# A change to a kernel

A Trainium2 kernel in raw Bass. Each change is traced through the code before it is run; then its result is given, and at the end why.

## The inputs

From the reference program:

~~~python
D_MODEL = 1024
BATCH = 1
SEQ = 256
DEPTH = 2
N_A = DEPTH // 2
N_B = DEPTH - N_A
N_DENSE = (DEPTH + 1) // 2
N_MOE = DEPTH // 2
GLA_HEADS = 4
GLA_DK = D_MODEL // 2 // GLA_HEADS
GLA_DV = D_MODEL // GLA_HEADS
GLA_QK = GLA_HEADS * GLA_DK
GLA_V = GLA_HEADS * GLA_DV
GLA_GATE_RANK = 16
GLA_GATE_NORM = 16.0
GLA_CHUNK = 64
GLA_IN = 2 * GLA_QK + GLA_V + GLA_GATE_RANK + GLA_V
SB_HEADS = 8
SB_HEAD_DIM = D_MODEL // SB_HEADS
SB_BLOCK = 128
FFN_DIM = 2816
N_EXPERTS = 8
TOP_K = 2
EXPERT_DIM = 3584
RMS_EPS = 1e-6
CTX_LEN = 256
GRID_W = 64
N_EVEN = (DEPTH + 1) // 2
N_ODD = DEPTH // 2
A_GROUPS = 4
A_GROUP_DIM = 128
A_WIDTH = A_GROUPS * A_GROUP_DIM
A_CHUNK = 128
B_HEADS = 4
B_HEAD_DIM = 128
B_WIDTH = B_HEADS * B_HEAD_DIM
B_CONV = 3
GDN_CHUNK = 64
AB_SPLITS = (A_WIDTH, 2 * A_WIDTH, 2 * A_WIDTH + 3 * B_WIDTH, 2 * A_WIDTH + 4 * B_WIDTH,
             2 * A_WIDTH + 4 * B_WIDTH + 2 * B_HEADS)
AB_IN = 2 * A_WIDTH + 4 * B_WIDTH + 4 * B_HEADS
C_HEADS = 8
def setup_inputs(seed=0):
    out = dict(first_inputs(seed))
    for name, value in second_inputs(seed + 1).items():
        if name != "x":
            out[name + "_2"] = value
    return out
def setup_inputs(seed=0):
    import zlib
    import numpy as np
    out = dict(_drawn_inputs(seed))
    spreads = {}
    factors = {'ada_b_2': 2.747,
     'norm1_g_2': 4.412,
     'norm2_g_2': 3.21,
     'a_ln_g_2': 8.0,
     'a_ln_b_2': 24.552,
     'b_norm_g_2': 8.0,
     'mla_q_norm_g_2': 8.0,
     'mla_kv_norm_g_2': 8.0,
     'final_g_2': 8.034}
    for name, (base, spread) in spreads.items():
        noise = np.random.default_rng([zlib.crc32(name.encode()), seed]).standard_normal(out[name].shape)
        drawn = base * np.exp(spread * noise) if base else spread * noise
        out[name] = __import__('jax').numpy.asarray(drawn.astype(out[name].dtype))
    for name, factor in factors.items():
        out[name] = (out[name] * factor).astype(out[name].dtype)
    return out
~~~

## The kernel

This version passes the check below. Parts that the changes do not touch are left out, as marked.

~~~python
from contextlib import ExitStack
import numpy as np
import concourse.bass as bass
from concourse import mybir
F32 = mybir.dt.float32
U32 = mybir.dt.uint32
ALU = mybir.AluOpType
ACT = mybir.ActivationFunctionType
AXX = mybir.AxisListType.X
P = 128
D = 1024
KT = D // P
# ... lines 13 to 18 left out
SBH = 8
# ... lines 20 to 26 left out
GH = 4
# ... lines 28 to 35 left out
class Done:
    def __init__(self, sem, chain):
        self.sem, self.n, self.chain = sem, 0, chain
    def by(self, ins):
        ins.then_inc(self.sem, 1)
        self.n += 1
        self.chain[-1][self] = self.n
        return self.n
def build(nc, stream, params, where, out):
# ... lines 45 to 47 left out
    with ExitStack() as ctx:
# ... lines 49 to 61 left out
        ps = ctx.enter_context(nc.psum_tensor("ps", [P, 8, 512], F32))
# ... lines 63 to 67 left out
        chain = [{}]
        tile_used = Done(sem("tile_used"), chain)
        pe_done = Done(sem("pe_done"), chain)
        act_done = Done(sem("act_done"), chain)
        dve_done = Done(sem("dve_done"), chain)
        pool_done = Done(sem("pool_done"), chain)
# ... lines 74 to 90 left out
        def c(name, a=0, b=None):
            off, n = where[name]
            return par[:, off + a:off + (n if b is None else b)]
        cur = [0]
        def reset(at=0):
# ... lines 96 to 107 left out
        block = ctx.enter_context(nc.Block())
        @block.sync
        def _(sp):
            first = where["first"]
            sp.dma_start(par[:, 0:first], params[:, 0:first]).then_inc(params_in, 16)
            for t in range(RING):
                sp.dma_start(ring[:, t, :], stream[t]).then_inc(landed[t], 16)
            sp.dma_start(par[:, first:width], params[:, first:width]).then_inc(rest_in, 16)
# ... lines 116 to 165 left out
        def norm_T_steps(x, outs, tok0, scratch, bank0=0, at=0, keep=False):
            for t in range(TT):
                @block.scalar
                def _(act):
                    after_all(act)
                    link(act, act_done, nc.scalar.activation(scratch[:, t, :], x[:, t, :], ACT.Square,
                                                             accum_out=small[:, at + t:at + t + 1]))
            yield
            @block.vector
            def _(dve):
                dve.wait_ge(act_done.sem, act_done.n)
                link(dve, dve_done, nc.vector.tensor_scalar(small[:, at + 2:at + 4], small[:, at:at + 2], 1.0 / D, EPS,
                                                            ALU.mult, ALU.add))
            @block.gpsimd
            def _(pool):
                pool.wait_ge(dve_done.sem, dve_done.n)
                inverse_root(pool, small[:, at + 4:at + 6], small[:, at + 2:at + 4])
            yield
            for t in range(TT):
                @block.vector
                def _(dve):
                    dve.wait_ge(pool_done.sem, pool_done.n)
                    o, i_ = (scratch[:, t, :], x[:, t, :]) if keep else (scratch[:, t, 0:P], ident)
# ... lines 189 to 204 left out
                for q in range(2):
                    b = bank0 + (2 * t + q) % 3
                    @(block.vector, block.scalar)[q]
                    def _(eng):
                        eng.wait_ge(pe_done.sem, pe_done.n - 1 + q)
                        for dst, gain, shift in outs:
                            for j in range(4):
                                k = 4 * q + j
                                o, i_ = dst[:, k, tok0 + t * P:tok0 + t * P + P], ps[:, b, j * P:j * P + P]
# ... lines 214 to 233 left out
            def _(pe):
                after_all(pe)
        SQUARES, SPREADS, ROOTS = 128, 136, 140
        def wait_marks(eng, marks):
            for d, n in marks:
                eng.wait_ge(d.sem, n)
# ... lines 240 to 250 left out
        def out_stage(src, ktiles, ntt, x, outs_of, diag, gate=None, hidden_ready=None, kept=None, last_rows=None,
# ... lines 252 to 256 left out
            if gate:
                layer, which, streams, rows, scr = gate
# ... lines 259 to 261 left out
            def products(n, t, first):
# ... lines 263 to 265 left out
                def _(pe):
                    wait_marks(pe, marks)
                    claim(pe, b)
                    for k in range(ktiles):
                        at = first + k // kper
                        if t == 0 and k % kper == 0:
                            pe.wait_ge(landed[at % RING], 16 * (at // RING + 1))
# ... lines 273 to 298 left out
            def add(n, t, summed, rows_known):
# ... lines 300 to 312 left out
                def _(act):
                    act.wait_ge(dve_done.sem, dve_done.n)
                    at = SQUARES + 2 * t + n
# ... lines 316 to 330 left out
                def _(pool):
                    pool.wait_ge(dve_done.sem, dve_done.n)
                    inverse_root(pool, small[:, r:r + 1], small[:, v:v + 1])
            def scale(t):
                r = small[:, ROOTS + t:ROOTS + t + 1]
                @block.vector
                def _(dve):
                    dve.wait_ge(pool_done.sem, pool_done.n)
                    o, i_ = (diag[:, t, :], ident) if kept is None else (kept[:, t, :], x(t))
                    dve_done.by(nc.vector.tensor_scalar(o, i_, r, float(D) ** 0.5, ALU.mult, ALU.mult))
# ... lines 341 to 358 left out
            def fill(t, marks):
                for b, q in zip(turned[t], range(2)):
                    @(block.vector, block.scalar)[q]
                    def _(eng):
                        eng.wait_ge(pe_done.sem, marks[q])
                        for dst, gain, shift in outs_of(t):
                            for j in range(4):
                                k = 4 * q + j
                                o, i_ = dst[:, k, t * P:t * P + P], ps[:, b, j * P:j * P + P]
# ... lines 368 to 383 left out
                    def _(dve):
                        dve.wait_ge(pool_done.sem, pool_done.n)
                        dve_done.by(nc.vector.scalar_tensor_tensor(x(t)[:, cols], x(t)[:, cols], r, last_rows[:, cols],
                                                                   ALU.mult, ALU.mult))
# ... lines 388 to 390 left out
            for n in range(2):
                first = tile_used.n
# ... lines 393 to 414 left out
        def _(act):
            for t in range(TT):
                act.dma_start(h[:, t, :], out["x"][t * P:t * P + P, :]).then_inc(x_in, 16)
        @block.gpsimd
        def _(pool):
            pool_done.by(nc.gpsimd.memset(half_pow, -0.5))
        for eng in (block.tensor, block.scalar, block.vector, block.gpsimd):
            @eng
            def _(e):
                e.wait_ge(params_in, 16)
                e.wait_ge(x_in, 16 * TT)
# ... lines 426 to 428 left out
        def _(dve):
            dve_done.by(nc.vector.memset(cond, 0.0))
        @block.scalar
        def _(act):
            act.wait_ge(dve_done.sem, dve_done.n)
            link(act, act_done, nc.scalar.activation(cond[:, :, 0:2], c("cond").rearrange("p (k n) -> p k n", k=KT),
                                                     ACT.Silu))
# ... lines 436 to 463 left out
                def _(dve):
                    after_all(dve)
                    dve_done.by(nc.vector.tensor_copy(arow[:, n % 2, :], ps[:, 7, 0:256]))
                yield
            @block.tensor
            def _(pe):
                after_all(pe)
                spread(pe, groups - 1)
            @block.vector
            def _(dve):
                after_all(dve)
                dve_done.by(nc.vector.tensor_tensor(ada_flat[:, 0:16 * groups], ps[:, 6, 0:16 * groups],
                                                    c("ada_b", 0, 16 * groups), ALU.add))
# ... lines 477 to 479 left out
            def _(dve):
                after_all(dve)
                link(dve, dve_done, nc.vector.tensor_scalar(small[:, a:b_], small[:, a:b_], 1.0 / n, EPS,
                                                            ALU.mult, ALU.add))
            @block.gpsimd
            def _(pool):
                after_all(pool)
                inverse_root(pool, small[:, a + 16:b_ + 16], small[:, a:b_])
# ... lines 488 to 533 left out
            def _(pool):
                pool_done.by(nc.gpsimd.memset(aT, 0.0))
# ... lines 536 to 545 left out
            def _(dve):
                after_all(dve)
                dve_done.by(nc.vector.tensor_copy(glr[0:16, :], ps[0:16, 0, 0:SEQ]))
# ... lines 549 to 567 left out
            def _(dve):
                after_all(dve)
                dve_done.by(nc.vector.scalar_tensor_tensor(la, ps[:, 1:3, :], 0.0, tmp, ALU.min, ALU.subtract))
# ... lines 571 to 598 left out
            def _(act):
                after_all(act)
                link(act, act_done, nc.scalar.activation(expe, expe, ACT.Exp))
                link(act, act_done, nc.scalar.activation(de, bend, ACT.Exp))
# ... lines 603 to 605 left out
            def _(pe):
                after_all(pe)
# ... lines 608 to 615 left out
            def _(pe):
                after_all(pe)
# ... lines 618 to 734 left out
        def _(pool):
            after_all(pool)
            pool_done.by(nc.gpsimd.tensor_copy(later_cond, cond))
# ... lines 738 to 755 left out
            def _(dve):
                dve.wait_ge(tile_used.sem, tile_used.n)
                rows_copied[n] = dve_done.by(nc.vector.tensor_copy(later_rows[:, n % 2, :], ps[:, 3, 0:256]))
# ... lines 759 to 774 left out
            def _(e):
                e.wait_ge(rest_in, 16 * (1 + TT))
# ... lines 777 to 799 left out
            def _(pe):
                begin(pe, 0)
                wait_marks(pe, ready[0])
                up(pe, 0, [slice(0, P)])
# ... lines 804 to 834 left out
        def _(dve):
            dve_done.by(nc.vector.memset(small[:, 480:496], 0.0))
# ... lines 837 to 868 left out
        def _(pool):
            pool.wait_ge(dve_done.sem, dve_done.n)
            inverse_root(pool, small[:, 166:168], small[:, 164:166])
# ... lines 872 to 894 left out
        kT, qT = take(SBH, SEQ), take(SBH, SEQ)
# ... lines 896 to 904 left out
        def _(act):
            nc.scalar.preload_act_table_set("natural_log_exp_and_others")
# ... lines 907 to 917 left out
            def _(pe):
                weights(pe)
                claim(pe, 0)
                part(pe, 0)
            finish()
            @block.tensor
            def _(pe):
                tile_used.by(part(pe, 1))
# ... lines 926 to 928 left out
            def _(dve):
                dve.wait_ge(tile_used.sem, tile_used.n)
                keys_known[n] = dve_done.by(nc.vector.tensor_copy(of_pair(kT, n), ps[:, 0, :]))
                freed[0] = [(dve_done, dve_done.n)]
# ... lines 933 to 1035 left out
        def _(pe):
            pe.wait_ge(dve_done.sem, dve_done.n)
# ... lines 1038 to 1098 left out
        def _(dve):
            dve_done.by(nc.vector.tensor_tensor(wsel[:, :, 0], top[:, :, 1], top[:, :, 0], ALU.subtract))
        @block.scalar
        def _(act):
            act.wait_ge(dve_done.sem, dve_done.n)
            act_done.by(nc.scalar.activation(wsel[:, :, 1], wsel[:, :, 0], ACT.Exp))
# ... lines 1105 to 1111 left out
        def _(dve):
            dve.wait_ge(pe_done.sem, ranks_summed)
            link(dve, dve_done, nc.vector.tensor_copy(rank_count.rearrange("p t n -> p (t n)"), ps[:, 4, 0:24]))
            dve_done.by(pick_of(dve, 0))
        first_picked = dve_done.n
        @block.vector
        def _(dve):
            link(dve, dve_done, nc.vector.tensor_reduce(over[:, 0:1], rank_count[:, TT, :], AXX, ALU.max))
            dve_done.by(nc.vector.tensor_scalar(flag, over[:, 0:1], float(CAP), None, ALU.is_gt))
# ... lines 1121 to 1222 left out
        def ctx_columns(t, q):
            (_, _), (gain, shift) = first_mod
            for j in range(4):
                k = 4 * q + j
                o, i_ = hT[:, k, t * P:t * P + P], ps[:, 6 + q, j * P:j * P + P]
# ... lines 1228 to 1238 left out
        def _(pe):
# ... lines 1240 to 1242 left out
            for e in range(EXPERTS):
                at = e * per
                pe.wait_ge(moe_tokens, e + 1)
                for s in range(nf if e == 0 else 0):
                    pe.wait_ge(landed[slot(at + s)], wait_of(at + s))
# ... lines 1248 to 1312 left out
        def _(act):
            wait_marks(act, routed)
            for e in range(EXPERTS):
                for s in range(nf):
# ... lines 1317 to 1319 left out
                    if e == 0 and s - 1 in ROWS_AT:
                        n = ROWS_AT.index(s - 1)
                        act.wait_ge(moe_rows, n + 2)
                        nc.scalar.activation(place[:, 4 * n + 2:4 * n + 4, :].rearrange("p e t -> p (e t)"), ps[:, 7, :],
                                             ACT.Copy).then_inc(moe_rows_out, 1)
# ... lines 1325 to 1484 left out
        def two_norms(t):
            gain_row = c("final1")
            taken = {}
            for first in (True, False):
                @block.scalar
                def _(act):
                    q = 1 if first else 0
                    act.wait_ge(pe_done.sem, last_spread[t]) if first else act.wait_ge(dve_done.sem, taken[0])
# ... lines 1493 to 1495 left out
                def _(dve):
                    q = 0 if first else 1
                    dve.wait_ge(pe_done.sem, last_spread[t]) if first else dve.wait_ge(act_done.sem, act_done.n - 1)
# ... lines 1499 to 1520 left out
            def _(pool):
                pool.wait_ge(dve_done.sem, dve_done.n)
                inverse_root(pool, r, v)
            @block.vector
            def _(dve):
                dve.wait_ge(pool_done.sem, pool_done.n)
                dve_done.by(nc.vector.tensor_scalar(lat_diag[:, t, :], ident, r[:, 0:1], float(D) ** 0.5,
                                                    ALU.mult, ALU.mult))
            return dve_done.n
        def lat_columns(t, scaled):
            (gain, shift), _ = first_mod
            marks = []
            for q in range(2):
# ... lines 1534 to 1543 left out
                def _(eng):
                    eng.wait_ge(pe_done.sem, pe_done.n)
                    for j in range(4):
                        k = 4 * q + j
                        o, i_ = hT[:, k, SEQ + t * P:SEQ + t * P + P], ps[:, b, j * P:j * P + P]
# ... lines 1549 to 1556 left out
        def first_units(pe, n, tok):
            w = ring[:, (tile_used.n + n) % RING, :].rearrange("p (k n) -> p k n", k=KT)
            for half in range(2):
                for k in range(KT):
                    last = nc.tensor.matmul(ps[:, 4 + 2 * n + half, tok], w[:, k, half * P:half * P + P], hT[:, k, tok],
# ... lines 1562 to 1594 left out
        qT, kT = take(GH, 512), take(GH, 512)
        kt, vt = take(T4, GH * P), take(T4, GH * P)
        gT = take(GH, 512)
        osum = take(T4, GH * P)
# ... lines 1599 to 1602 left out
        W = GH * P
# ... lines 1604 to 1611 left out
        vecs = lambda x: x.unsqueeze(2).to_broadcast([P, GH, P])
        heads = lambda x: x.rearrange("p (h n) -> p h n", h=GH)
        both = lambda m: m.unsqueeze(1).to_broadcast([P, GH, P])
# ... lines 1615 to 1618 left out
        def marks_here():
            return [(d, n) for d, n in chain[-1].items() if n]
        def others(marks):
            return [(d, n) for d, n in marks if d not in (tile_used, pe_done)]
        def adopt(*lists):
            for marks in lists:
                for d, n in marks:
                    chain[-1][d] = max(chain[-1].get(d, 0), n)
        def leave(*banks):
            for b in banks:
                freed[b] = others(marks_here())
                busy.discard(b)
        def some_bank():
            while not set(range(8)) - busy:
# ... lines 1633 to 1635 left out
            adopt(freed[b])
# ... lines 1637 to 1640 left out
        def tile_products(kind, banks):
            halves = []
            w = None
            for half in range(2):
                while banks[half] in busy:
# ... lines 1646 to 1662 left out
        def evacuated(halves, banks, dsts, func, after=()):
            for mark, b, dst in zip(halves, banks, dsts):
                @block.scalar
                def _(act):
                    wait_marks(act, [mark, *after])
                    act_done.by(nc.scalar.activation(dst, ps[:, b, :], func))
                    freed[b] = [(act_done, act_done.n)]
                busy.discard(b)
        def value_rows(banks):
            while busy & set(banks):
# ... lines 1673 to 1700 left out
            values.extend(marks_here())
        def projections():
# ... lines 1703 to 1709 left out
            units_known.extend(marks_here())
            while not {3, 5} <= set(conv_done):
# ... lines 1712 to 1715 left out
            gates_of.extend(marks_here())
        def conv_steps(n, bank, cb):
            while n not in used:
                yield
            adopt([(tile_used, used[n])])
            kind = n // 2
            tap = lambda j, i: c("conv_qkv")[:, j * 12 + 2 * n + i:j * 12 + 2 * n + i + 1]
            full = [(qT, kT, cb)[kind][:, (2 * n + i) % 4 if kind < 2 else i, :] for i in range(2)]
            @block.scalar
            def _(act):
                after_all(act)
                for i in range(2):
                    act_done.by(nc.scalar.activation(cb[:, i, :], ps[:, bank[i], :], ACT.Copy, scale=tap(1, i)))
# ... lines 1729 to 1741 left out
            def _(act):
                after_all(act)
                for i in range(2):
                    act_done.by(nc.scalar.activation(full[i], cb[:, i, :], ACT.Silu))
# ... lines 1746 to 1748 left out
                def _(act):
                    after_all(act)
                    for i in range(2):
                        act_done.by(nc.scalar.activation(cb[:, i, :], full[i], ACT.Square))
# ... lines 1753 to 1765 left out
                def _(dve):
                    after_all(dve)
                    dve_done.by(nc.vector.tensor_scalar(st, ps[:, bank[0], 0:2 * T4], EPS, None, ALU.add))
                @block.gpsimd
                def _(pool):
                    after_all(pool)
                    inverse_root(pool, st, st)
# ... lines 1773 to 1819 left out
            conv_done[n] = marks_here()
# ... lines 1821 to 1824 left out
        def decay_lane():
# ... lines 1826 to 1836 left out
            def _(dve):
                after_all(dve)
                link(dve, dve_done, nc.vector.tensor_copy(abv.rearrange("p t n -> p (t n)"), ps[:, 2, 0:64]))
                dve_done.by(nc.vector.tensor_tensor(lal, abv[:, :, 0:8], bc8(c("dt_bias")), ALU.add))
# ... lines 1841 to 1885 left out
            def _(dve):
                after_all(dve)
                dve_done.by(nc.vector.scalar_tensor_tensor(bgs, egs, -1.0, beta, ALU.mult, ALU.mult))
            yield
            decays.extend(marks_here())
            leave(2)
        def mixed_rows():
            while not values or 1 not in conv_done:
                yield
            adopt(values, conv_done[1])
# ... lines 1896 to 1915 left out
            def _(dve):
                after_all(dve)
                for t in range(T4):
                    last = nc.vector.scalar_tensor_tensor(vn[:, t, :], vn[:, t, :], small[:, 24 + t:25 + t],
                                                          c("ln_g"), ALU.mult, ALU.mult)
# ... lines 1921 to 1923 left out
            def _(dve):
                for t in range(T4):
                    last = nc.vector.tensor_tensor(vn[:, t, :], vn[:, t, :], c("ln_b"), ALU.add)
                dve_done.by(last)
            yield
            while not units_known:
                yield
            adopt(units_known)
            for g in range(4):
                b = yield from some_bank()
                @block.tensor
                def _(pe):
                    after_all(pe)
                    for t in range(T4):
                        last = nc.tensor.matmul(ps[:, b, t * P:t * P + P], vn[:, t, g * P:g * P + P],
                                                c("ws", g * P, g * P + P), start=True, stop=True)
# ... lines 1940 to 1942 left out
                def _(dve):
                    after_all(dve)
                    bsr = c("bs", g * P, g * P + P).unsqueeze(1).to_broadcast([P, T4, P])
# ... lines 1946 to 1951 left out
            spatial.extend(marks_here())
        side_by_side([decay_lane(), projections(), conv_lane((2, 3), (4, 5), gT[:, 0:2, :]),
                      conv_lane((4, 5), (6, 7), gT[:, 2:4, :]), conv_lane((0, 1), (0, 1), osum[:, 0:2, :]), mixed_rows()])
        HB = P // 2
        blocks2 = [slice(0, HB), slice(HB, P)]
        compact = lambda x: x.rearrange("p (h n) -> p h n", h=GH)
        small_both = lambda m: m.unsqueeze(1).to_broadcast([P, GH, HB])
        ident_c = c("ident_c")
        CW = GH * HB
        arrived = {}
        room += [vn[:, t, :] for t in range(T4)]
        order_of = ((0, 1, 2, 3), (1, 0, 3, 2))
        hs_of = lambda n: slice(n * P, n * P + P)
        hc_of = lambda n: slice(n * HB, n * HB + HB)
        class Strand:
            def __init__(self, d):
                self.d = d
                self.pairs = [room.pop(0) for _ in range(2)]
                self.attn = [room.pop(0) for _ in range(2)]
                self.start, self.xt, self.ul, self.full, self.S, self.rows, self.kdec = (room.pop(0) for _ in range(7))
                self.b_level, self.b_prep, self.b_pair, self.b_state = (4 * d + n for n in range(4))
                self.tri = c(f"tri{d}")
                self.src, self.dst = (blocks2[0], blocks2[1]) if d == 0 else (blocks2[1], blocks2[0])
                self.prepared, self.begun, self.inverted, self.crossed, self.solved = [], [], [], [], []
            def level(self, lev):
                return small_both(c(f"lev{self.d}_{lev}"))
# ... lines 1978 to 1983 stand in the diff
            for step, T in enumerate(order_of[x.d]):
                while step >= 2 and len(lane_marks[x.d]) < step - 1 or len(x.begun) < step:
                    yield
                if step >= 2:
                    adopt(lane_marks[x.d][step - 2])
                if step:
                    adopt(x.begun[step - 1])
                tok = slice(T * P, T * P + P)
                pair, at = x.pairs[step % 2], x.attn[step % 2]
                Atc, A6 = pair[:, 0:CW], pair[:, CW:W]
                UM, TM = x.start[:, 0:CW], x.start[:, CW:W]
                gc = gcs[:, T, cols]
                def products(left, right):
                    @block.tensor
                    def _(pe):
                        after_all(pe)
# ... lines 2000 to 2013 stand in the diff
                def _(dve):
                    after_all(dve)
                    for n in range(GH):
                        last = nc.vector.tensor_scalar(at[:, hs_of(n)], ps[:, b, hs_of(n)], gc[:, n:n + 1], 0.0,
                                                       ALU.subtract, ALU.min)
                    dve_done.by(last)
                yield
                products(lambda n: col(beta, T, n).to_broadcast([P, P]), lambda n: ident)
                @block.scalar
                def _(act):
# ... lines 2024 to 2051 stand in the diff
                    after_all(pe)
                    for n in range(GH):
                        for b_ in blocks2:
                            last = nc.tensor.matmul(ps[b_, b, hc_of(n)], UM[b_, hc_of(n)], ident_c[b_, :],
                                                    start=True, stop=True)
                    pe_done.by(last)
                @block.gpsimd
                def _(pool):
                    after_all(pool)
                    pool_done.by(nc.gpsimd.tensor_tensor(heads(at), heads(at), both(x.tri), ALU.mult))
                yield
                @block.scalar
                def _(act):
                    after_all(act)
                    act_done.by(nc.scalar.activation(TM, ps[:, b, 0:CW], ACT.Copy))
                x.prepared.append(marks_here())
                yield
        def invert(x):
            X, TM = x.xt[:, 0:CW], x.xt[:, CW:W]
            UM, XT = x.ul[:, 0:CW], x.ul[:, CW:W]
            @block.gpsimd
            def _(pool):
                after_all(pool)
                pool_done.by(nc.gpsimd.memset(x.full, 0.0))
            def masked(step, lev):
                @block.vector
                def _(dve):
                    after_all(dve)
                    dve_done.by(nc.vector.tensor_tensor(compact(X), compact(x.pairs[step % 2][:, 0:CW]), x.level(lev), ALU.mult))
            ahead = False
            for step in range(T4):
                while len(x.prepared) <= step:
                    yield
                adopt(x.prepared[step])
                if not ahead:
                    masked(step, 1)
                    yield
                for lev in range(1, 6):
                    UM0, TM0 = (x.start[:, 0:CW], x.start[:, CW:W]) if lev == 1 else (UM, TM)
                    @block.tensor
                    def _(pe):
                        after_all(pe)
                        for n in range(GH):
# ... lines 2095 to 2101 left out
                    def _(act):
                        after_all(act)
                        act_done.by(nc.scalar.activation(XT, ps[:, x.b_level, 0:CW], ACT.Copy))
                    copied = act_done.n
                    if lev < 5:
                        masked_at, ahead = (step, lev + 1), True
                    else:
                        masked_at, ahead = (step + 1, 1), len(x.prepared) > step + 1
                    if ahead:
                        if lev == 5:
                            adopt(x.prepared[step + 1])
                        @block.vector
                        def _(dve):
                            dve.wait_ge(pe_done.sem, first_known)
                            if lev == 5:
                                wait_marks(dve, x.prepared[step + 1])
                            dve_done.by(nc.vector.tensor_tensor(compact(X), compact(x.pairs[masked_at[0] % 2][:, 0:CW]),
# ... lines 2119 to 2121 left out
                    def _(pe):
                        pe.wait_ge(act_done.sem, copied)
                        after_all(pe)
                        for n in range(GH):
# ... lines 2126 to 2128 left out
                            for b_ in blocks2:
                                last = nc.tensor.matmul(ps[b_, x.b_pair, hc_of(GH + n)], UM0[b_, hc_of(n)],
# ... lines 2131 to 2133 left out
                    if lev == 1 and step:
                        while len(x.crossed) < step:
                            yield
                        adopt(x.crossed[step - 1])
                    if lev == 5 and step:
                        while len(x.solved) < step:
                            yield
                        adopt(x.solved[step - 1])
                    @block.vector
                    def _(dve):
# ... lines 2144 to 2147 left out
                        else:
                            for b_ in blocks2:
                                last = nc.vector.tensor_tensor(heads(x.full)[b_, :, b_], compact(UM)[b_],
                                                               compact(ps[:, x.b_pair, 0:CW])[b_], ALU.subtract)
                        dve_done.by(last)
                    if lev == 1:
                        x.begun.append(marks_here())
                    if lev == 5:
                        x.inverted.append(marks_here())
                    yield
        def follow(x):
            b, cols, S, r_ = x.b_state, x.cols(), x.S, x.rows
            for step, T in enumerate(order_of[x.d]):
                tok = slice(T * P, T * P + P)
                be, bgc, eg = beta[:, T, cols], bgs[:, T, cols], egs[:, T, cols]
                ed, ge = ed_all[:, T, cols], ge_all[:, T, cols]
                pair, at = x.pairs[step % 2], x.attn[step % 2]
                A6, side = pair[:, CW:W], pair[x.dst, CW:W]
                @block.gpsimd
                def _(pool):
                    after_all(pool)
                    nc.gpsimd.tensor_tensor(heads(r_), heads(vt[:, T, :]), vecs(be), ALU.mult)
                    pool_done.by(nc.gpsimd.tensor_tensor(heads(x.kdec), heads(kt[:, T, :]), vecs(ed), ALU.mult))
                if step:
                    @block.tensor
                    def _(pe):
                        after_all(pe)
                        for n in range(GH):
                            last = nc.tensor.matmul(ps[:, b, hs_of(n)], kT[:, n, tok], S[:, hs_of(n)], start=True, stop=True)
# ... lines 2177 to 2179 left out
                    def _(dve):
                        after_all(dve)
                        for n in range(GH):
                            hs = hs_of(n)
# ... lines 2184 to 2188 left out
                    def _(pe):
                        after_all(pe)
                        for n in range(GH):
                            last = nc.tensor.matmul(ps[:, b, hs_of(n)], qT[:, n, tok], S[:, hs_of(n)], start=True, stop=True)
                        pe_done.by(last)
                    yield
                    if step % 2 == 0:
                        @block.scalar
                        def _(act):
                            after_all(act)
                            for n in range(GH):
                                last = nc.scalar.activation(osum[:, T, hs_of(n)], ps[:, b, hs_of(n)], ACT.Copy,
                                                            scale=eg[:, n:n + 1])
                            act_done.by(last)
                    else:
                        while T not in arrived:
                            yield
                        adopt(arrived[T])
                        @block.vector
                        def _(dve):
                            after_all(dve)
                            for n in range(GH):
                                o = osum[:, T, hs_of(n)]
                                last = nc.vector.scalar_tensor_tensor(o, ps[:, b, hs_of(n)], eg[:, n:n + 1], o,
# ... lines 2213 to 2215 left out
                while len(x.inverted) <= step:
                    yield
                adopt(x.inverted[step])
                @block.tensor
                def _(pe):
                    after_all(pe)
                    for n in range(GH):
# ... lines 2223 to 2228 left out
                def _(act):
                    after_all(act)
                    act_done.by(nc.scalar.activation(side, ps[x.dst, b, 0:CW], ACT.Copy))
                yield
                @block.tensor
                def _(pe):
                    after_all(pe)
                    for n in range(GH):
                        last = nc.tensor.matmul(ps[x.src, b, hc_of(n)], side[:, hc_of(n)],
                                                heads(x.full)[x.dst, n, x.dst], start=True, stop=True)
# ... lines 2239 to 2241 left out
                def _(dve):
                    after_all(dve)
                    dve_done.by(nc.vector.tensor_scalar(heads(x.full)[x.src, :, x.dst], compact(ps[:, b, 0:CW])[x.src],
                                                        -1.0, None, ALU.mult))
                yield
                @block.tensor
                def _(pe):
                    after_all(pe)
                    for n in range(GH):
                        last = nc.tensor.matmul(ps[:, b, hs_of(n)], x.full[:, hs_of(n)], r_[:, hs_of(n)],
# ... lines 2252 to 2256 left out
                def _(act):
                    after_all(act)
                    act_done.by(nc.scalar.activation(r_, ps[:, b, :], ACT.Copy))
                yield
                if step < T4 - 1:
                    @block.tensor
                    def _(pe):
                        after_all(pe)
                        for n in range(GH):
                            last = nc.tensor.matmul(ps[:, b, hs_of(n)], x.kdec[:, hs_of(n)], r_[:, hs_of(n)],
# ... lines 2267 to 2270 left out
                    def _(dve):
                        after_all(dve)
                        if step == 0:
                            last = nc.vector.tensor_copy(S, ps[:, b, :])
                        else:
                            for n in range(GH):
                                hs = hs_of(n)
# ... lines 2278 to 2282 left out
                def _(pe):
                    after_all(pe)
                    for n in range(GH):
                        last = nc.tensor.matmul(ps[:, b, hs_of(n)], at[:, hs_of(n)], r_[:, hs_of(n)], start=True, stop=True)
                    pe_done.by(last)
                yield
                if step == 0:
                    @block.scalar
                    def _(act):
                        after_all(act)
                        act_done.by(nc.scalar.activation(osum[:, T, :], ps[:, b, :], ACT.Copy))
                else:
                    @block.vector
                    def _(dve):
                        after_all(dve)
                        dve_done.by(nc.vector.tensor_tensor(osum[:, T, :], osum[:, T, :], ps[:, b, :], ALU.add))
                if step % 2 == 0:
                    arrived[T] = marks_here()
                lane_marks[x.d].append(marks_here())
                yield
            lanes_end.extend(others(marks_here()))
# ... lines 2304 to 2311 left out
        def tail_turn(half):
            @block.tensor
            def _(pe):
                claim(pe, 4, 5)
                pe.wait_ge(dve_done.sem, tail_scaled[half])
                for n in range(GH):
# ... lines 2318 to 2324 left out
            def _(dve):
                cols = slice(2 * half * P, (2 * half + 2) * P)
                for n in range(GH):
# ... lines 2328 to 2333 left out
        def tail_norm(half):
            while min(len(lane_marks[d]) for d in range(2)) < 2 * half + 2:
                yield
            adopt(*(lane_marks[d][2 * half + 1] for d in range(2)))
# ... lines 2338 to 2340 left out
            def _(act):
                after_all(act)
                for t in range(2):
                    for n in range(GH):
                        m = GH * t + n
# ... lines 2346 to 2351 left out
            def _(dve):
                after_all(dve)
                dve_done.by(nc.vector.tensor_scalar(v, sq, 1.0 / P, EPS, ALU.mult, ALU.add))
            @block.gpsimd
            def _(pool):
                after_all(pool)
                inverse_root(pool, root, v)
            yield
            @block.vector
            def _(dve):
                after_all(dve)
                for t in range(2):
                    x = heads(osum[:, 2 * half + t, :])
                    last = nc.vector.tensor_tensor(x, x, vecs(root[:, GH * t:GH * t + GH]), ALU.mult)
# ... lines 2366 to 2385 left out
        conv_sides = Done(conv_side, chain)
        def conv_feed_forward(layer, ntok, finish, ready):
# ... lines 2388 to 2402 left out
            def up(pe, f, tok):
                w = ring[:, (t0 + f) % RING, :].rearrange("p (k n) -> p k n", k=KT)
                for half in range(2):
                    for k in range(KT):
                        last = nc.tensor.matmul(ps[:, 2 * BANKS_CONV[f % RING] + half, tok],
                                                w[:, k, half * P:half * P + P], hT[:, k, tok],
# ... lines 2409 to 2427 left out
            def _(act):
                for f in range(nf):
# ... lines 2430 to 2433 left out
                    for half, buf in enumerate((cg, cu)):
                        nc.scalar.activation(buf[:, b, :], ps[:, 2 * b + half, 0:ntok], ACT.Copy,
# ... lines 2436 to 2439 left out
            def _(dve):
                for f in range(nf):
                    b = BANKS_CONV[f % RING]
                    dve.wait_ge(conv_centre, 2 * (c0 + f + 1))
                    for half, buf in enumerate((cg, cu)):
                        x, o = ps[:, 2 * b + half, 0:ntok], buf[:, b, :]
# ... lines 2446 to 2448 left out
                    for half, buf in enumerate((cg, cu)):
                        x, o = ps[:, 2 * b + half, 0:ntok], buf[:, b, :]
# ... lines 2451 to 2499 left out
        def key_lane():
# ... lines 2501 to 2503 left out
            def part(pe, t, k0, first):
                at = first + k0 // 4
                if t == 0:
                    pe.wait_ge(landed[at % RING], 16 * (at // RING + 1))
# ... lines 2508 to 2515 left out
            first = tile_used.n
            @block.tensor
            def _(pe):
                for t in range(3):
                    part(pe, t, 0, first)
# ... lines 2521 to 2528 left out
            def _(dve):
                after_all(dve)
                for t in range(T4):
                    dve_done.by(nc.vector.tensor_copy(zkv[:, t, :], ps[:, t, 0:320]))
# ... lines 2533 to 2562 left out
            def _(dve):
                after_all(dve)
                nc.vector.tensor_scalar(ckvT[:, 0, :], ps[:, 0, :], c("kv_n")[:, 0:1], None, ALU.mult)
                dve_done.by(nc.vector.tensor_copy(krT, ps[:, 2, :]))
            @block.scalar
            def _(act):
                after_all(act)
                act_done.by(nc.scalar.activation(ckvT[:, 1, :], ps[:, 1, :], ACT.Copy, scale=c("kv_n")[:, 1:2]))
# ... lines 2571 to 2593 left out
                    def _(dve):
                        wait_marks(dve, [known])
                        free[b] = [(dve_done, dve_done.by(nc.vector.tensor_copy(dst, ps[:, b, :])))]
                else:
                    @block.scalar
                    def _(act):
                        wait_marks(act, [known])
                        free[b] = [(act_done, act_done.by(nc.scalar.activation(dst, ps[:, b, :], ACT.Copy)))]
# ... lines 2602 to 2608 left out
            def _(pe):
                after_all(pe)
# ... lines 2611 to 2614 left out
            def _(dve):
                after_all(dve)
                for t in range(TT):
                    dve_done.by(nc.vector.tensor_copy(zq[:, t, :], ps[:, 4 + t, 0:384]))
# ... lines 2619 to 2651 left out
            def _(pe):
                after_all(pe)
# ... lines 2654 to 2674 left out
                def _(act):
                    after_all(act)
                    act_done.by(nc.scalar.activation(qnT[:, 4 * n:4 * n + 4, :].rearrange("p h t -> p (h t)"),
                                                     ps[:, 6:8, :].rearrange("p b n -> p (b n)"), ACT.Copy))
# ... lines 2679 to 2689 left out
            def _(dve):
                after_all(dve)
                dve_done.by(nc.vector.tensor_copy(qrT.rearrange("p k t -> p (k t)"), ps[:, 4:6, :]))
# ... lines 2693 to 2714 left out
                    def _(dve):
                        after_all(dve)
                        link(dve, dve_done, nc.vector.reduce_max(st[:, 0:1], ps[:, b0, :], AXX))
                        dve_done.by(nc.vector.tensor_scalar(st[:, 1:2], st[:, 0:1], -scale, None, ALU.mult))
                    yield
                    @block.scalar
                    def _(act):
                        after_all(act)
                        act_done.by(nc.scalar.activation(pp, ps[:, b0, :], ACT.Exp, bias=st[:, 1:2], scale=scale,
                                                         accum_out=st[:, 2:3]))
# ... lines 2725 to 2757 left out
                def _(dve):
                    after_all(dve)
                    dve_done.by(nc.vector.tensor_copy(oT[:, hh, :], ps[:, b0, 0:SEQ]))
# ... lines 2761 to 2768 left out
        (sc_l, sh_l), _ = modulation(1, 1, c("norm2_1"))
# ... lines 2770 to 2790 left out
def weight_stream(i, order):
# ... lines 2792 to 2796 left out
    def rows(w, col, cols=512, kper=4):
# ... lines 2798 to 2875 left out
def parameters(i):
# ... lines 2877 to 2929 left out
        before = (j < k) if d == 0 else (j > k)
# ... lines 2931 to 2946 left out
    where, at = {"first": sum(out[name].shape[1] for name in early)}, 0
# ... lines 2948 to 2970 left out
~~~

## The check

Each version is built for the chip and then run in the instruction-level simulator with its race detector on. The run must end, and the outputs must be finite and agree with the reference within bounds. A version can fail by a data race, a semaphore race, a deadlock, NaN or inf, wrong values, a read of memory that it has not written, or a refusal by the build. The simulator fills memory that was never written with NaN and refuses most reads of bytes that still belong to an earlier tile. The race detector takes semaphore waits and drains, with what follows from them, as order. Queue order serves between TensorE's matmuls and transposes, except in the row-tile case below; on another engine it does not order a compute instruction's write after an earlier compute instruction's read, whatever the distance. It also counts as data races, when nothing orders them, two engines on one PSUM bank and 32-partition quadrant, reads included; two matmuls from different row tiles of one tiling mode into one bank and quadrant; and two Pool instructions in which different Q7 cores both read or both write the same 16 partitions, the cores being counted from each operand's start partition. A wait on an engine's compute instruction covers its earlier compute instructions. Most reads of SBUF or PSUM bytes last written under another tensor's name are refused, padding included.

## Change 1, to the kernel above

~~~diff
--- before.py
+++ after.py
@@ -1978,6 +1978,9 @@
             def cols(self):
                 return slice(4 * self.d, 4 * self.d + GH)
         strands = [Strand(d) for d in range(2)]
+        key_products = [c("ws"), c("bs")]
+        query_products = [c("ln_g"), c("ln_b")]
+        keys_kept, queries_kept, taken_again = {}, {}, {}
         def prepare(x):
             b, cols = x.b_prep, x.cols()
             col = lambda m, T, n: m[:, T, 4 * x.d + n:4 * x.d + n + 1]
@@ -2000,14 +2003,19 @@
                         for n in range(GH):
                             last = nc.tensor.matmul(ps[:, b, hs_of(n)], left(n), right(n), start=True, stop=True)
                         pe_done.by(last)
-                def times(first, compacted):
+                def times(first, by):
                     @block.vector
                     def _(dve):
                         after_all(dve)
                         for o, rows, cs in ((Atc, blocks2[0], blocks2[0]), (Atc, blocks2[1], blocks2[1]), (A6, x.src, x.dst)):
-                            i_ = heads(first)[rows, :, cs] if compacted is None else compact(o)[rows]
-                            last = nc.vector.tensor_tensor(compact(o)[rows], i_, heads(ps[:, b, :])[rows, :, cs], ALU.mult)
+                            i_ = heads(first)[rows, :, cs] if first is not None else compact(o)[rows]
+                            last = nc.vector.tensor_tensor(compact(o)[rows], i_, heads(by)[rows, :, cs], ALU.mult)
                         dve_done.by(last)
+                def keep(buf):
+                    @block.scalar
+                    def _(act):
+                        after_all(act)
+                        act_done.by(nc.scalar.activation(buf, ps[:, b, :], ACT.Copy))
                 products(lambda n: col(lal, T, n).to_broadcast([P, P]), lambda n: x.tri)
                 yield
                 @block.vector
@@ -2024,28 +2032,59 @@
                     after_all(act)
                     act_done.by(nc.scalar.activation(at, at, ACT.Exp))
                 yield
-                times(at, None)
-                yield
-                products(lambda n: kT[:, n, tok], lambda n: kT[:, n, tok])
-                yield
-                times(None, True)
+                times(at, ps[:, b, :])
+                yield
+                of_keys, of_queries = key_products[T % 2], query_products[T % 2]
+                again = step % 2
+                if again:
+                    while T not in keys_kept:
+                        yield
+                    adopt(keys_kept[T])
+                    times(None, of_keys)
+                else:
+                    if step:
+                        while T - 2 not in taken_again:
+                            yield
+                        adopt(taken_again[T - 2])
+                    products(lambda n: kT[:, n, tok], lambda n: kT[:, n, tok])
+                    yield
+                    times(None, ps[:, b, :])
+                    keep(of_keys)
+                    keys_kept[T] = marks_here()
                 yield
                 @block.gpsimd
                 def _(pool):
                     after_all(pool)
                     link(pool, pool_done, nc.gpsimd.tensor_tensor(compact(UM), compact(Atc), x.level(0), ALU.mult))
                     pool_done.by(nc.gpsimd.tensor_tensor(compact(UM), small_both(ident_c), compact(UM), ALU.subtract))
-                @block.tensor
-                def _(pe):
-                    pe.wait_ge(dve_done.sem, dve_done.n)
-                    for n in range(GH):
-                        last = nc.tensor.matmul(ps[:, b, hs_of(n)], kT[:, n, tok], qT[:, n, tok], start=True, stop=True)
-                    pe_done.by(last)
-                yield
-                @block.vector
-                def _(dve):
-                    dve.wait_ge(pe_done.sem, pe_done.n)
-                    dve_done.by(nc.vector.tensor_tensor(at, at, ps[:, b, :], ALU.mult))
+                if again:
+                    while T not in queries_kept:
+                        yield
+                    @block.vector
+                    def _(dve):
+                        wait_marks(dve, queries_kept[T])
+                        dve_done.by(nc.vector.tensor_tensor(at, at, of_queries, ALU.mult))
+                    taken_again[T] = marks_here()
+                else:
+                    copied_keys = [(act_done, chain[-1][act_done])]
+                    @block.tensor
+                    def _(pe):
+                        pe.wait_ge(dve_done.sem, dve_done.n)
+                        wait_marks(pe, copied_keys)
+                        for n in range(GH):
+                            last = nc.tensor.matmul(ps[:, b, hs_of(n)], kT[:, n, tok], qT[:, n, tok], start=True, stop=True)
+                        pe_done.by(last)
+                    multiplied = [(pe_done, pe_done.n)]
+                    yield
+                    @block.vector
+                    def _(dve):
+                        wait_marks(dve, multiplied)
+                        dve_done.by(nc.vector.tensor_tensor(at, at, ps[:, b, :], ALU.mult))
+                    @block.scalar
+                    def _(act):
+                        wait_marks(act, multiplied)
+                        act_done.by(nc.scalar.activation(of_queries, ps[:, b, :], ACT.Copy))
+                    queries_kept[T] = [(act_done, act_done.n)]
                 yield
                 @block.tensor
                 def _(pe):
~~~

### Trace

1. Hunks in the diff's order.
 - After `strands`: aliases `key_products` (params `ws`, `bs`), `query_products` (`ln_g`, `ln_b`), and three dicts keyed by T.
 - `times(first, by)`: the second operand becomes an argument, either `ps[:, b, :]` or an SBUF alias.
 - `keep(buf)`: a ScalarE copy of bank b into an alias, after `after_all(act)`.
 - Key part: even steps compute the key products, multiply and keep them; odd steps read the kept copy.
 - Query part: odd steps multiply by the kept copy. Even steps run the matmul into bank b, then a VectorE multiply and a ScalarE copy, both waiting on `multiplied`.
 - Bank b is `b_prep = 4 * d + 1`, so bank 1 for strand 0 and bank 5 for strand 1.

2. Sizes of the aliases. `c("ws", g * P, g * P + P)` and the same slice of `bs` run g to 3, so each has 512 columns if nothing follows. `ln_g` and `ln_b` multiply or add against `vn[:, t, :]`, which is read in four slices of 128, so 512 columns. `ps[:, b, :]` is also 512 columns. The shapes agree, and `heads(by)` splits 512 into 4 x 128.

3. Are the aliases still needed when they are overwritten? The printed readers are in `mixed_rows`: PE reads `ws`, VectorE reads `bs`, `ln_g` and `ln_b`. That lane belongs to the `side_by_side` call that stands before the strands. `keep` issues `after_all(act)` before its first write. How `side_by_side` merges lane marks is left out; no printed later reader of the four parameters appears.

4. Who produces and who consumes? `order_of = ((0, 1, 2, 3), (1, 0, 3, 2))`.
 - Step 0: strand 0 computes T=0 into `ws`/`ln_g`; strand 1 computes T=1 into `bs`/`ln_b`.
 - Step 1: strand 0 takes T=1 and strand 1 takes T=0. Each yields until the other's dict entry exists, and those entries come from step 0, which waits on neither dict.
 - Step 2: strand 0 is at T=2 and waits for `taken_again[0]`, set by strand 1 in step 1. Strand 1 at T=3 waits for `taken_again[1]`, set by strand 0 in step 1.
 - Step 3: T=3 and T=2, from step 2 of the other strand.
 No cycle arises in these loops.

5. Is a kept copy overwritten at T=2 before it is read? `taken_again[0]` is `marks_here()` taken after the VectorE multiply by `of_queries`. Strand 0 adopts it before `products`, and `keep(of_keys)` calls `after_all(act)`. The later query copy waits only on `multiplied`, but it sits on the same ScalarE queue behind `keep`, whose wait already covered the old reader. The write-after-read order holds.

6. Reading of the kept keys: `adopt(keys_kept[T])` followed by `times(None, of_keys)` with `after_all(dve)` waits for the ScalarE copy. Operand legality: `compact(o)[rows]` and `heads(by)[rows, :, cs]` start on the same partition, so the two SBUF inputs share a quadrant.

7. Even step, key part, bank 1 at strand 0, T=0. PE writes the products. `times(None, ps[:, b, :])` reads the bank on VectorE and advances `dve_done` through `by`, which enters the mark in `chain[-1]`. `keep(of_keys)` then runs `after_all(act)`, which covers that mark, so ScalarE reads bank 1 after VectorE has finished. The two readers of one bank are ordered here.

8. Odd step, `at`: the multiply waits only for `queries_kept[T]`. Its `at` input was written by the ScalarE Exp, and `times(at, ...)` plus `times(None, of_keys)` on the same VectorE queue both began with `after_all(dve)`; the second also waited for the first's read of `at`. The in-place write is covered.

9. Even step, query part, PE: `pe.wait_ge(dve_done.sem, dve_done.n)` covers VectorE's last `times`, and `wait_marks(pe, copied_keys)` covers the ScalarE read in `keep`. The matmuls overwrite bank b after both readers, and `multiplied` holds the resulting `pe_done` count.

10. Even step, query part, the two evacuations. Is anything between them?
 - VectorE: `wait_marks(dve, multiplied)`, then `tensor_tensor(at, at, ps[:, b, :], ALU.mult)`, all 128 partitions of bank b.
 - ScalarE: `wait_marks(act, multiplied)`, then `activation(of_queries, ps[:, b, :], ACT.Copy)`, the same 128 partitions of the same bank.
 Each waits for the one `pe_done` value. ScalarE does not wait for the `dve_done` increment of the multiply, and VectorE does not wait for the `act_done` of the copy. Unlike `keep`, this block has no `after_all(act)`. Both can start as soon as the fourth matmul finishes.

11. Could an earlier wait order them indirectly? VectorE's prior waits and ScalarE's prior waits (in `keep`) all concern instructions before the matmul. Queue order on either engine says nothing about the other. The diff shows the two blocks adjacent, with no yield or wait between. So the pair is unordered at strand 0 step 0 (bank 1), strand 1 step 0 (bank 5), and again at both step 2s.

12. Are two reads harmless? The Trainium skill's PSUM page states that ScalarE-read with VectorE-read on one bank and quadrant raises `PSUM_COLLISION`, reads against reads included, and that colliding readers mostly get wrong data. The check counts reads of one bank and quadrant by two engines as a data race. The data are the same, but the bank conflict remains.

13. After the pair: the next PE transposes into bank b use `after_all(pe)`, and both marks went through `by`, so the bank's reuse is ordered. `queries_kept[T] = [(act_done, act_done.n)]` names the copy itself.

14. Weighing: dict waits, alias reuse and shapes close on the printed lines, subject to the left-out lane merge. The unordered pair in step 10 stands on every schedule and is met on the first step of either strand. The forecast is that the race detector reports a PSUM bank conflict between the VectorE multiply and the ScalarE copy of `ps[:, b, :]`.

Verdict before the run: it fails with a data race (chance of passing: 4 in 100).

### Result

The version failed with a data race.

~~~text
PsumBankConflict: PSUM bank conflict (core 0): Activation READ(ps) and the earlier DVE READ(ps) both use PSUM bank 1, partitions 0-31, and nothing orders them: the earlier instruction is DVE instruction #655 and engine Activation is only synchronized with DVE instructions through #651.
Prior Instruction I-12417 : DVE TensorTensor wait:S[pe_done]>=104 out=[dt.float32@arena_set+17728:[[19968, 128], [1, 512]]] in=[dt.float32@arena_set+17728:[[19968, 128], [1, 512]], dt.float32@ps_set+512:[[4096, 128], [1, 512]]] op=AluOpType.mult  update:S[dve_done]++1
Current Instruction I-12421 : ACT Activation wait:S[pe_done]>=104 out=[dt.float32@par_set+2792:[[8676, 128], [1, 512]]] in=[dt.float32@ps_set+512:[[4096, 128], [1, 512]], 0, 1, 0] func=ActivationFunctionType.Copy  update:S[act_done]++1
~~~

## Trying a fix

Step 10 found it: DVE TensorTensor I-12417 and Activation I-12421 both read PSUM bank 1, both behind pe_done>=104. The multiply is DVE instruction #655, Activation is synchronized only through #651. The copy needs the multiply's dve_done count as well.

~~~diff
--- before.py
+++ after.py
@@ -2083,5 +2083,5 @@
                     @block.scalar
                     def _(act):
-                        wait_marks(act, multiplied)
+                        wait_marks(act, multiplied + [(dve_done, dve_done.n)])
                         act_done.by(nc.scalar.activation(of_queries, ps[:, b, :], ACT.Copy))
                     queries_kept[T] = [(act_done, act_done.n)]
~~~

The multiply is the last DVE instruction traced before the copy, so dve_done.n names it and orders the two reads of bank b in both strands. The multiply waits only for the matmuls, so the new wait closes no cycle. The kept-copy handoffs and the reuse of the bank already wait for their marks. What remains is a left-out later reader of ws, bs, ln_g or ln_b, or the merge in side_by_side; both look small. Chance of passing: 90 in 100.

The patched version passed the check.

The patch cures the fault: the added wait makes the copy follow the multiply in both strands, and with it the check reports no other fault. It gives up only the overlap of the two reads, which the bank did not allow; the kept `multiplied` wait is redundant, since the multiply already waits for it. The patched version was not run on a chip. The try named left-out readers and the lane merge as open risks, not as the cause.

## Why change 1 failed

The deciding rule is the check's: two engines on one PSUM bank and 32-partition quadrant conflict, reads included, unless something orders them. A shared wait on the producer orders neither reader. In the original kernel the VectorE multiply was the only reader of this matmul's products, so no second engine needed a wait. A chip would be exposed as well: the Trainium skill's PSUM page reports an error for such a pair and mostly wrong data for colliding readers.

The trace in hindsight. Steps 10 and 11 decided it and hold: both evacuations wait for "the one `pe_done` value", and no indirect order joins them. Step 12 applied the read-against-read rule, which the message bears out. Step 3 rested on the left-out lane merge and step 2 on the parameter widths; the patched version keeps the aliases and passes the check, which bears both out. The dict loops of step 4 run while the kernel is built, and that build ended, so none of them waits forever. The trace named no second fault, and none showed.

To carry over. When a change adds a second reader of a PSUM bank on another engine, check whether the two touch the same 32-partition quadrant of the bank. If they do, one reader must be ordered after the other, for example by semaphore waits, directly or through a chain of waits; a shared wait on the producing matmul does not order them, and two reads still conflict.
